# A change to a kernel

A Trainium2 kernel in raw Bass. Each change is traced through the code before it is run; then its result is given, and at the end why.

## The inputs

From the reference program:

~~~python
D_MODEL = 1024
BATCH = 1
SEQ = 512
DEPTH = 2
GRID_W = 64
EPS = 1e-6
A_HEADS = 8
A_KV_HEADS = 2
A_HEAD_DIM = 64
A_GROUP = A_HEADS // A_KV_HEADS
A_BLOCK = 128
ROPE_THETA = 10000.0
ROPE_FREQS = A_HEAD_DIM // 4
DN_HEADS = 8
DN_DK = 64
DN_DV = 64
DN_CONV_W = 5
DN_CHUNK = 64
D_FF = 2816
FFN_CONV_W = 3
N_BRANCH = 2
A_Q = A_HEADS * A_HEAD_DIM
A_KV = A_KV_HEADS * A_HEAD_DIM
DN_QK = DN_HEADS * DN_DK
DN_V = DN_HEADS * DN_DV
SPLIT_SIZES = (A_Q, A_KV, A_KV, DN_QK, DN_QK, DN_V, 2 * DN_HEADS, 2 * DN_HEADS, DN_V, N_BRANCH * D_MODEL)
N_IN = A_Q + 2 * A_KV + 2 * DN_QK + 2 * DN_V + 4 * DN_HEADS + N_BRANCH * D_MODEL
N_MEM = 256
HEAD_DIM = 128
RET_HEADS = D_MODEL // (2 * HEAD_DIM)
RET_DK = HEAD_DIM
RET_DV = HEAD_DIM
RET_CHUNK = 128
ROPE_BASE = 10000.0
HG_HEADS = D_MODEL // (2 * HEAD_DIM)
HG_DK = HEAD_DIM
HG_DV = HEAD_DIM
HG_CHUNK = 64
F_FLOOR = 1e-6
DSA_HEADS = D_MODEL // HEAD_DIM
DSA_HD = HEAD_DIM
DSA_BRANCHES = ((128, 1), (512, 4), (2048, 16))
def setup_inputs(seed=0):
    out = dict(first_inputs(seed))
    for name, value in second_inputs(seed + 1).items():
        if name != "x":
            out[name + "_2"] = value
    return out
def setup_inputs(seed=0):
    import zlib
    import numpy as np
    out = dict(_drawn_inputs(seed))
    spreads = {}
    factors = {'q_norm_g': 8.0,
     'k_norm_g': 8.0,
     'ev_ret_norm_g_2': 7.442,
     'ev_hg_norm_g_2': 7.356,
     'od_q_norm_g_2': 8.0,
     'od_k_norm_g_2': 8.0,
     'xa_norm_g_2': 8.0,
     'xa_mem_norm_g_2': 8.0,
     'xa_q_norm_g_2': 8.0,
     'xa_k_norm_g_2': 8.0,
     'ffn_conv_b_2': 8.0}
    for name, (base, spread) in spreads.items():
        noise = np.random.default_rng([zlib.crc32(name.encode()), seed]).standard_normal(out[name].shape)
        drawn = base * np.exp(spread * noise) if base else spread * noise
        out[name] = jnp.asarray(drawn.astype(out[name].dtype))
    for name, factor in factors.items():
        out[name] = (out[name] * factor).astype(out[name].dtype)
    return out
~~~

## The kernel

This version passes the check below. Parts that the changes do not touch are left out, as marked.

~~~python
from contextlib import ExitStack, contextmanager
import numpy as np
import concourse.bass as bass
from concourse import mybir
P = 128
D_MODEL, SEQ, DEPTH = 1024, 512, 2
KB = D_MODEL // P
NCH = SEQ // P
EPS = 1e-6
A_HEADS, A_KV, A_HD = 8, 2, 64
DN_HEADS, DN_D, DN_CONV_W = 8, 64, 5
D_FF = 2816
FB = D_FF // P
N_MEM, HD = 256, 128
EV_HEADS, OD_HEADS, XA_HEADS, XA_HD = 4, 8, 4, 256
REL_BUCKETS, REL_MAX_DIST = 32, 2048
LEVELS = [1, 2, 4, 8, 16, 32, 64]
TOEP_W = 640
SLOTS = 4
FFN_PARTS = (12, 10)
SLAB_TILES = max(KB, *FFN_PARTS)
def columns(spec):
    at, out = 0, {}
    for name, width in spec:
        out[name] = (at, width)
        at += width
    return out, at
PAR_SPEC = []
for _l in range(DEPTH):
    PAR_SPEC += [(f"mix_g{_l}", KB), (f"q_g{_l}", 1), (f"k_g{_l}", 1), (f"conv{_l}", 12 * DN_CONV_W),
                 (f"a_log{_l}", 1), (f"dt{_l}", 1), (f"dn_g{_l}", 1), (f"ffn_g{_l}", KB), (f"fconv{_l}", 2 * FB * 3)]
for _l in range(DEPTH):
    PAR_SPEC += [(f"mix2_g{_l}", KB), (f"xa_g{_l}", KB), (f"mem_g{_l}", KB), (f"xq_g{_l}", 2), (f"xk_g{_l}", 2),
                 (f"ffn2_g{_l}", KB), (f"gconv{_l}", FB * 3), (f"gbias{_l}", FB)]
PAR_SPEC += [("ret_g", EV_HEADS), ("hg_g", EV_HEADS), ("lb", 3 * EV_HEADS), ("oq_g", 1), ("ok_g", 1), ("rel", OD_HEADS)]
PAR, PAR_N = columns(PAR_SPEC)
CST, CST_N = columns([
    ("ident", P), ("ones", P), ("centre", P), ("half", P), ("grid_perm", P), ("rot_perm", P), ("tri_f", P), ("tri_b", P),
    ("lev_u", 7 * 64), ("rowpick", 16), ("pick2", 126), ("pick1", 127), ("zeta", EV_HEADS), ("cd", EV_HEADS), ("eps", 5)])
GRID, GRID_N = columns([("cosg", SEQ), ("sing", SEQ), ("bias_f", P), ("bias_b", P)])
EPS_MULT = [1.0, 64.0, 128.0, 256.0, 64 * EPS]
EVEN, EVEN_N = columns([("cosr", SEQ), ("sinr", SEQ), ("decay", EV_HEADS * P), ("xi", EV_HEADS * P)])
ODD, ODD_N = columns([("bucket", TOEP_W)])
def build(nc, w_k8, w_k12, w_k10, xT, memT, par, cst, even, odd, outT, scratch, gate_rows, x_rows):
    F, R = mybir.dt.float32, mybir.dt.float32r
    ALU, ACT, AX = mybir.AluOpType, mybir.ActivationFunctionType, mybir.AxisListType
    MUL, ADD, SUB = ALU.mult, ALU.add, ALU.subtract
    ctx = ExitStack()
    with ctx:
        def sb(name, shape, dtype=F):
            return ctx.enter_context(nc.sbuf_tensor(name, shape, dtype))
        def views(*parts):
            with ExitStack() as shared:
                return [shared.enter_context(nc.sbuf_tensor(name, [P, n], R)) for name, n in parts]
        def sem(name):
            return ctx.enter_context(nc.semaphore(name))
        X = sb("X", [P, KB * SEQ])
        H_LO, = views(("H_LO", KB * SEQ))
        H = sb("H", [P, KB * SEQ])
        W_LOS, = views(("W_LOS", SLOTS * SLAB_TILES * P))
        SLABS = sb("SLABS", [P, SLOTS * SLAB_TILES * P])
        W_LO, SLAB = ([t[:, s * SLAB_TILES * P:(s + 1) * SLAB_TILES * P] for s in range(SLOTS)] for t in (W_LOS, SLABS))
        ACT_HI, ACT_LO, H_LO2, H_HI = views(("ACT_HI", 12 * SEQ), ("ACT_LO", 12 * SEQ), ("H_LO2", KB * SEQ),
                                            ("H_HI", KB * SEQ))
        ARENA = sb("ARENA", [P, 40 * SEQ])
# ... lines 66 to 71 stand in the diff
        KTOK = sb("KTOK", [P, SEQ])
        ROWS_R, = views(("ROWS_R", SEQ))
        VTOK = sb("VTOK", [P, SEQ])
        W_HI = views(*((f"W_HI{s}", SLAB_TILES * P) for s in range(SLOTS)))
        WORK = sb("WORK", [P, 7168])
        SCAN = sb("SCAN", [P, 2 * SEQ])
        DX = sb("DX", [P, 2 * SEQ])
        FACTORS = sb("FACTORS", [P, SEQ])
        KR = sb("KR", [P, 4 * P], R)
        GTOK = sb("GTOK", [P, NCH * 48])
        COLS = sb("COLS", [P, 6 * 64])
        OUTER_PRODUCT = sb("OUTER_PRODUCT", [P, 256])
        KCOL = sb("KCOL", [P, 64])
        RSTD = sb("RSTD", [P, 64])
        STAT = sb("STAT", [P, 64])
        PSUM = ctx.enter_context(nc.psum_tensor("PSUM", [P, 8 * SEQ], F))
        BANK = [PSUM[:, b * SEQ:(b + 1) * SEQ] for b in range(8)]
        def A(i, n=SEQ):
            return ARENA[:, bass.ds(i * SEQ, n)]
        def blk(t, i, n=SEQ, w=SEQ):
            return t[:, bass.ds(i * w, n)]
        def C(name, j=0, n=None):
            a, w = CST[name]
            return CONST[:, a + j * P:a + j * P + (n or P)]
        def eps_col(m):
            return CONST[:, CST["eps"][0] + EPS_MULT.index(m):CST["eps"][0] + EPS_MULT.index(m) + 1]
        def G(name, j=0, w=1):
            return PARAM[:, bass.ds(j * 1 + PAR[name][0], w)]
        def tiles(ap, n):
            return ap.rearrange("p (n c) -> p n c", n=n)
        def spread(ap, n):
            return ap.unsqueeze(2).broadcast_to([ap.shape[0], ap.shape[1], n])
        def each(ap, n):
            return ap.unsqueeze(1).broadcast_to([ap.shape[0], n, ap.shape[1]])
        mm = nc.tensor.matmul
        par_in, x_in, mem_in, even_in, odd_in = (sem(n) for n in ("par_in", "x_in", "mem_in", "even_in", "odd_in"))
        slab_in = [sem(f"slab_in{s}") for s in range(SLOTS)]
        slab_split = [sem(f"slab_split{s}") for s in range(SLOTS)]
        h_hi, h_split = sem("h_hi"), sem("h_split")
        bank_full = [sem(f"bank_full{b}") for b in range(4)]
        bank_free = [sem(f"bank_free{b}") for b in range(4)]
        squares_added, out_done = sem("squares_added"), sem("out_done")
        sq_done, ss_done, rt_done = sem("sq_done"), sem("ss_done"), sem("rt_done")
        dve_step, act_step, pool_step = sem("dve_step"), sem("act_step"), sem("pool_step")
        tap_done, conv_done, silu_done, act_ready = (sem(n) for n in ("tap_done", "conv_done", "silu_done", "act_ready"))
        root_done, turned, rstd_ready, gain_psum = (sem(n) for n in ("root_done", "turned", "rstd_ready", "gain_psum"))
        model_sums, own_sums = sem("model_sums"), sem("own_sums")
        normed, rot_done, qk_ready, factors_ready = sem("normed"), sem("rot_done"), sem("qk_ready"), sem("factors_ready")
        tok_psum, tok_ready = sem("tok_psum"), sem("tok_ready")
        s_done, max_done, p_done, pn_done, pt_done, ptc_done, o_done, oc_done = (
            sem(n) for n in ("s_done", "max_done", "p_done", "pn_done", "pt_done", "ptc_done", "o_done", "oc_done"))
        mixed_ready = sem("mixed_ready")
        scaled, factor_rows = sem("scaled"), sem("factor_rows")
        dn = {n: sem("dn_" + n) for n in (
            "logit", "exps", "gates", "gtok_psum", "cum_psum", "gate_act", "cols", "cumx", "row_psum", "row_lo",
            "rows", "tok_psum", "ktok", "vtok", "pick_a", "pick_v", "diff", "decay", "scaled", "kk", "m", "qk", "gp", "gpe",
            "qd", "kd", "unit", "inv", "diag", "x32_psum", "x32", "t32_psum", "t32", "turn_psum", "turn", "x64_psum", "x64",
            "t64_psum", "t64", "ks", "r", "vn", "vz", "su", "s", "o", "oc", "oz", "zero", "squared", "square_sums", "square_roots")}
        bias_in, kr_ready, grid_in, mem_again = sem("bias_in"), sem("kr_ready"), sem("grid_in"), sem("mem_again")
        gate_out, gate_in = [sem(f"gate_out{i}") for i in range(4)], [sem(f"gate_in{i}") for i in range(4)]
        attn_gates, dn_gates = sem("attn_gates"), sem("delta_gates")
        ev = {n: sem("ev_" + n) for n in ("lb", "lbe")}
        od = {n: sem("od_" + n) for n in ("row_psum", "rowc", "rows_out", "band_even", "band_odd", "band_used")}
        block = ctx.enter_context(nc.Block())
        class Need:
            def __init__(self):
                self.seen, self.turn, self.per = {}, None, {}
            def __call__(self, s, n=1):
                k = s.name
                self.seen[k] = self.seen.get(k, 0) + n
                if self.turn is None:
                    return self.seen[k]
                if k not in self.per:
                    raise AssertionError(f"{k} is not counted in this loop")
                return self.turn * self.per[k] + self.seen[k]
            skip = __call__
            @contextmanager
            def loop(self, eng, count, per):
                self.per = {s.name: n for s, n in per.items()}
                start = {k: self.seen.get(k, 0) for k in self.per}
# ... lines 152 to 193 left out
        def gates_sp(sp, first, l):
            base = [need_sp.seen[bank_full[b].name] for b in range(2)]
            def store(k):
                i = (k - (GATES - SPILLED)) % 4
                sp.wait_ge(bank_free[k % 2], gate_used[l][k])
                sp.dma_start(gate_rows[k - (GATES - SPILLED)], STAGE[i]).then_inc(gate_out[i], 16)
# ... lines 200 to 221 left out
        def split_weights(pool, slabs, width=KB, first=None):
            need = need_pool
            def turn(count, first=None):
                for s in range(count):
# ... lines 226 to 233 left out
                    nc.gpsimd.tensor_tensor(lo, raw, hi.bitcast(F), SUB).then_inc(slab_split[s], 1)
# ... lines 235 to 356 left out
        def model_rows_pe(pe):
            pe.wait_ge(rstd_ready, need_pe(rstd_ready))
            for t in range(NCH):
                last = mm(tl(BANK[5], t), RSTD[:, t:t + 1].broadcast_to([P, P]), C("ident"), start=True, stop=True)
# ... lines 361 to 363 left out
        def h_lo_dve(dve, k, lo, hi, x=None):
            dve.wait_ge(h_hi, need_dve(h_hi))
            nc.vector.tensor_tensor(lo(k), x(k) if x else blk(H, k), hi(k).bitcast(F), SUB).then_inc(h_split, 1)
        def model_dve(dve, gain, hi, lo, add=True):
# ... lines 368 to 375 left out
            for k in range(KB):
# ... lines 377 to 383 left out
                nc.vector.scalar_tensor_tensor(lo(k), xb, G(gain, k), hi(k).bitcast(F), MUL, SUB).then_inc(h_split, 1)
# ... lines 385 to 449 left out
        def norms_pe(pe, *specs, gains=(0, 1), between=None, seed=None):
# ... lines 451 to 472 left out
            for b, (c, i, h) in enumerate(plan):
# ... lines 474 to 476 left out
                rows = P // w
                for t in range(c["n"] // P):
                    for hh in range(w):
                        last = mm(BANK[gains[b % 2]][hh * rows:(hh + 1) * rows, t * P:(t + 1) * P],
                                  rstd_col(specs, i, h * w + hh, t).broadcast_to([P, rows]), C("ident"), start=True, stop=True)
# ... lines 482 to 669 left out
        def gate_copy_act(act, k):
# ... lines 671 to 675 left out
            else:
                i = (k - (GATES - SPILLED)) % 4
                dst = STAGE[i]
                if k >= GATES - SPILLED + 4:
                    act.wait_ge(gate_out[i], 16 * (2 * delta_l[0] + 1))
# ... lines 681 to 797 left out
        def grid_dve(dve, l):
# ... lines 799 to 804 left out
            def rope(x, bank, tmp, rot, hi, lo):
# ... lines 806 to 813 left out
                nc.vector.tensor_tensor(lo, tmp, hi.bitcast(F), SUB).then_inc(qk_ready, 1)
# ... lines 815 to 854 left out
        PER_LAYER = dict(gate_act=5, squared=2, square_sums=10, square_roots=10, cumx=1, row_psum=1, row_lo=1, rows=1, tok_psum=4, ktok=4, vtok=4, pick_a=4, pick_v=4, diff=8,
                         decay=8, scaled=8, kk=8, m=8, qk=8, gp=8, gpe=8, qd=8, kd=4, unit=2, inv=5, diag=4, x32_psum=8, x32=8,
# ... lines 857 to 869 left out
        def tl(t, k):
            return t[:, k * P:(k + 1) * P]
# ... lines 872 to 879 left out
        def col(q, p, d, n, hh, p0=0, p1=P):
            c = q * 64 + n * 16 + d * 8 + 2 * p + hh
# ... lines 882 to 884 left out
        def pick_buffer(p, d, hh):
            if p < 2:
                return blk(W_LOS, 4 * p + 2 * d + hh)
            return blk(H_HI if d else H_LO2, 2 * p + hh)
        def half_rows(d, hh):
            return CONST[:, CST["rowpick"][0] + d * 8 + hh:CST["rowpick"][0] + d * 8 + hh + 1]
# ... lines 891 to 926 left out
        def delta_prep_act(act):
# ... lines 928 to 935 left out
            nc.scalar.activation(ROWS_R[:], G_ROWS[:], ACT.Copy).then_inc(dn["gate_act"], 1)
# ... lines 937 to 956 left out
            for d, tri in enumerate(("tri_f", "tri_b")):
                mm(tiles(G_SUMS[:, 0:64], NCH)[:, :, 8 * d:8 * d + 8], C(tri), g[d], start=True, stop=True)
                last = mm(tiles(G_SUMS[:, 64:128], NCH)[:, :, 8 * d:8 * d + 8], C("ones"), g[d], start=True, stop=True)
            last.then_inc(dn["cum_psum"], 1)
            tokens_pe(pe, 0)
            pe.wait_ge(*nth("cumx", 1))
            for n in range(NCH):
                last = mm(tl(G_ROWS, n), tl(DX, n), C("ident"), start=True, stop=True)
            last.then_inc(dn["row_psum"], 1)
            pe.wait_ge(oc_done, need(oc_done))
            tokens_pe(pe, 1)
        def delta_prep_dve(dve, l):
            need = need_dve
            dve.wait_ge(*nth("kroot", 1))
            nc.vector.tensor_tensor(KEY_FACTOR, KEY_NORM, KEY_NORM, MUL).then_inc(dve_step, 1)
            dve.wait_ge(dve_step, need(dve_step))
            nc.vector.reciprocal(KEY_FACTOR, KEY_FACTOR).then_inc(dve_step, 1)
            dve.wait_ge(dve_step, need(dve_step))
            dve.wait_ge(oc_done, need(oc_done, 4))
            dve.wait_ge(*nth("cum", 1))
            nc.vector.tensor_copy(DX[:, 0:SEQ].rearrange("p (n g r) -> p n g r", n=NCH, g=8),
                                  tiles(cols64(CUM), NCH).unsqueeze(2).broadcast_to([P, NCH, 8, 16])).then_inc(dn["cumx"], 1)
            nc.vector.tensor_tensor(by_head(BETA), tiles(GTOK[:], NCH)[:, :, 32:48].rearrange("p n (d h) -> p n d h", d=2),
                                    tiles(KEY_FACTOR, NCH).unsqueeze(2).broadcast_to([P, NCH, 2, 8]), MUL).then_inc(dve_step, 1)
            dve.wait_ge(*nth("cum_exp", 1))
            nc.vector.tensor_tensor(cols64(E_REST), G_SUMS[:, 64:128], cols64(CUM), SUB).then_inc(dn["cols"], 1)
            dve.wait_ge(dve_step, need(dve_step))
            nc.vector.tensor_scalar(cols64(NEG_BETA), cols64(BETA), -1.0, None, MUL).then_inc(dve_step, 1)
            nc.vector.tensor_scalar(cols64(NEG_EG), cols64(NEG_EG), -1.0, None, MUL).then_inc(dve_step, 1)
            dve.wait_ge(dve_step, need(dve_step, 2))
            dve.wait_ge(*nth("row_hi", 1))
            hi = ROWS_R[:].bitcast(F)
            nc.vector.tensor_scalar(BASE[64:96, :], hi[64:96, :], -1.0, None, MUL)
            nc.vector.tensor_tensor(BASE[96:128, :], hi[96:128, :], G_ROWS[96:128, :], SUB)
            nc.vector.tensor_tensor(ROWS_R[32:64, :], G_ROWS[32:64, :], hi[32:64, :], SUB).then_inc(dn["row_lo"], 1)
        QUERY_SQ = [scratch_unit(6), scratch_unit(7), SQ[:, 0:SEQ], SQ[:, SEQ:]]
        QUERY_ROWS = FACTORS[0:64, :]
        def y_norm(l):
            return norm_blocks(6, PAIRS, "half", 64 * EPS, 1.0 / DN_D, src=lambda p: BANK[p][:], ready=lambda p: nth("oz", p + 1),
                               sqs=[DX[:, 0:SEQ], DX[:, SEQ:]], root=VTOK[0:64, :])
        def first_blocks(d):
            return ((0, 1), (2, 3)) if d == 0 else ((1, 0), (3, 2))
        def first_half(d):
            return (0, 64) if d == 0 else (64, 0)
        INVERSE_ROWS, INVERSE_COLS, TURNED_IN, DIAG_BLOCKS = (1, 4), (2, 5), 3, (3, 4)
        def weights_there(l):
            return 80 if l else 32
        def x_there(l):
            return weights_there(l) + 16
        def early_bank(j):
            return 4 + j % 4
        def delta_act(act):
            need = need_act
            l = delta_l[0]
            def compact(d, p0, p1):
                act.wait_ge(*nth("m", 2 * p1 - 1 + d))
                for c in range(4):
                    last = nc.scalar.activation(tiles(COMPACT[d], 32)[32 * c:32 * c + 32, 8 * p0:8 * p1, :],
                                                tiles(MAT[d], 32)[32 * c:32 * c + 32, 8 * p0:8 * p1, 32 * c:32 * c + 32], ACT.Copy)
                return last
            def picks(p):
                for hh in range(2):
                    last = nc.scalar.activation(pick_buffer(p, 0, hh), BASE, ACT.Copy, scale=half_rows(0, 2 * p + hh))
                last.then_inc(dn["pick_a"], 1)
            def key_tokens(p):
                act.wait_ge(*nth("tok_psum", p + 1))
                if p == PAIRS - 1:
                    for i in (0, 1):
                        act.wait_ge(gate_out[i], 32 * (l + 1))
                nc.scalar.activation(KDEC_F[p], BANK[4 + 2 * (p % 2)][:], ACT.Copy).then_inc(dn["ktok"], 1)
            key_tokens(0)
            key_tokens(1)
            act.wait_ge(*nth("rows", 1))
            picks(0)
            picks(1)
            for p in range(PAIRS):
                for d in range(2):
                    act.wait_ge(*nth("diff", 2 * p + d + 1))
                    nc.scalar.activation(qkd(p, d), pair2(2 * d), ACT.Exp).then_inc(dn["decay"], 1)
                    if p == 0:
# ... lines 1037 to 1042 stand in the diff
            last.then_inc(dn["squared"], 1)
            compact(0, PAIRS - 1, PAIRS).then_inc(dn["diag"], 1)
            def keep(j):
                act.wait_ge(*nth(f"early{j}", 1))
                nc.scalar.activation(blk(X, j), BANK[early_bank(j)][:], ACT.Copy).then_inc(dn["square_roots"], 1)
            keep(0)
            for k in range(0, KB, 2):
                last = nc.scalar.activation(H[:, k * SEQ:(k + 2) * SEQ], H[:, k * SEQ:(k + 2) * SEQ], ACT.Sigmoid)
            last.then_inc(attn_gates, 1)
            for j in range(1, 4):
                keep(j)
            act.wait_ge(*nth("qsum", 1))
            nc.scalar.activation(QUERY_ROWS, BANK[0][0:64, :], ACT.Copy, scale=DN_D * DN_D * EPS).then_inc(dn["square_roots"], 1)
            compact(1, 0, PAIRS).then_inc(dn["diag"], 1)
            for j in range(4, KB):
                keep(j)
            for i in range(2 * PAIRS):
                p, d = i % PAIRS, 1 - i // PAIRS
                act.wait_ge(*nth("gp", i + 1))
                if d == 0 and p == 2:
                    act.wait_ge(*nth("m", 2 * PAIRS - 1))
                nc.scalar.activation(qdec(p, d), BANK[i % 4][:], ACT.Exp).then_inc(dn["gpe"], 1)
            for d in range(2):
                blocks, (h0, h1) = first_blocks(d), first_half(d)
                act.wait_ge(*nth("inv", INVERSE_COLS[d]))
                for c in range(4):
                    last = nc.scalar.activation(tiles(MAT[d], 32)[32 * c:32 * c + 32, :, 32 * c:32 * c + 32],
                                                tiles(TTC, 32)[32 * c:32 * c + 32], ACT.Copy)
                last.then_inc(dn["diag"], 1)
                for p in range(0, PAIRS, 2):
                    both = [(4 * d + q, 3 * (q % 2), q) for q in (p, p + 1)]
                    for u, b, q in both:
                        act.wait_ge(*nth("x32_psum", u + 1))
                        for c0, c1 in blocks:
                            last = nc.scalar.activation(X32[q % 2][32 * c1:32 * c1 + 32, :], BANK[b][32 * c1:32 * c1 + 32, 0:256], ACT.Copy)
                        last.then_inc(dn["x32"], 1)
                    for u, b, q in both:
                        act.wait_ge(*nth("t32_psum", u + 1))
                        for c0, c1 in blocks:
                            last = nc.scalar.activation(tiles(mat(q, d), 8)[32 * c0:32 * c0 + 32, :, 32 * c1:32 * c1 + 32],
                                                        tiles(BANK[b][:, 256:512], 8)[32 * c0:32 * c0 + 32], ACT.Copy)
                        last.then_inc(dn["t32"], 1)
                    for u, b, q in both:
                        act.wait_ge(*nth("turn_psum", u + 1))
                        if u < 2:
                            act.wait_ge(*nth("inv", TURNED_IN))
                        nc.scalar.activation(tiles(L64[q % 2], 8)[h0:h0 + 64], tiles(pair2(b + 1), 8)[h0:h0 + 64, :, h0:h0 + 64], ACT.Copy
                                             ).then_inc(dn["turn"], 1)
                    for u, b, q in both:
                        act.wait_ge(*nth("x64_psum", u + 1))
                        nc.scalar.activation(L64[q % 2][h1:h1 + 64, :], BANK[b][h1:h1 + 64, :], ACT.Copy).then_inc(dn["x64"], 1)
                    for u, b, q in both:
                        act.wait_ge(*nth("t64_psum", u + 1))
                        nc.scalar.activation(tiles(mat(q, d), 8)[h0:h0 + 64, :, h1:h1 + 64], tiles(BANK[b + 1], 8)[h0:h0 + 64], ACT.Copy
                                             ).then_inc(dn["t64"], 1)
            for g in range(2):
                for step in range(NCH):
                    for c in range(4):
                        p, d = 2 * g + c // 2, c % 2
                        n = step if d == 0 else NCH - 1 - step
                        act.wait_ge(*nth("vn", 16 * g + 4 * step + c + 1))
                        for hh in range(2):
                            last = nc.scalar.activation(VN_[c][:, hh * 64:hh * 64 + 64], BANK[4 + c][:, P + hh * 64:P + hh * 64 + 64],
                                                        ACT.Copy, scale=col(BETA, p, d, n, hh))
                        last.then_inc(dn["vz"], 1)
                act.wait_ge(*nth("o", g + 1))
                for p in (2 * g, 2 * g + 1):
                    nc.scalar.activation(A(6 + p), BANK[p][:], ACT.Copy, scale=G(f"dn_g{l}")).then_inc(dn["oc"], 1)
            norms_act(act, y_norm(l))
            norms_done(act)
        def delta_pe(pe):
            need = need_pe
            l = delta_l[0]
            pe.wait_ge(kr_ready, 1)
            def decays(p, d):
                pe.wait_ge(*nth("pick_v" if d else "pick_a", p + 1))
                if p:
                    pe.wait_ge(*nth("decay", 2 * (p - 1) + d + 1))
                for hh in range(2):
                    bank = BANK[2 * d + hh]
                    mm(tiles(bank, NCH), KR[:, 0:P], each(KR[:, (1 + d) * P:(2 + d) * P], NCH), start=True, stop=False,
                       skip_group_check=True)
                    for n in range(NCH):
                        last = mm(tl(bank, n), tl(pick_buffer(p, d, hh), n), tl(ROWS_R, n), start=False, stop=n == NCH - 1,
                                  skip_group_check=True)
                last.then_inc(dn["diff"], 1)
            def products(p, bank, first):
                for n in range(NCH):
                    for hh in range(2):
                        h0, h1 = 64 * hh, 64 * hh + 64
                        last = mm(tl(BANK[bank + hh], n), A(10 + p)[h0:h1, n * P:(n + 1) * P], A(first + p)[h0:h1, n * P:(n + 1) * P],
                                  start=True, stop=True)
                last.then_inc(dn["kk"], 1)
            def keys(p):
                if p >= 2:
                    pe.wait_ge(*nth("m", 2 * p - 2))
                else:
                    pe.wait_ge(*nth("ktok", p + 3))
                    pe.wait_ge(*nth("vtok", p + 3))
                products(p, 4 + 2 * (p % 2), 10)
            def queries(p):
                if p:
                    pe.wait_ge(*nth("qk", 2 * p))
                else:
                    pe.wait_ge(*nth(f"kept{KB - 1}", 1))
                products(p, 6, 6)
            def spread(i):
                p, d = i % PAIRS, 1 - i // PAIRS
                if i < PAIRS:
# ... lines 1152 to 1162 stand in the diff
            pe.wait_ge(*nth("cum_exp", 1))
            decays(0, 1)
            tokens_pe(pe, 2)
            tokens_pe(pe, 3)
            decays(1, 0)
            keys(0)
            decays(1, 1)
            keys(1)
            for p in range(2, PAIRS):
                decays(p, 0)
                decays(p, 1)
                keys(p)
            def early(j):
                if j < 4:
                    pe.wait_ge(*nth("m", 6 if j < 2 else 8))
                else:
                    pe.wait_ge(*nth(f"kept{j - 4}", 1))
                for k in range(4):
                    last = mm(BANK[early_bank(j)][:], tl(blk(X, j), k), A(k), start=k == 0, stop=k == 3)
                last.then_inc(dn["square_sums"], 1)
            pe.wait_ge(x_in, weights_there(l))
            for j in range(4):
                early(j)
            pe.wait_ge(*nth("decay", 2 * PAIRS))
            pe.wait_ge(*nth("qsq", 1))
            for p in range(PAIRS):
                last = mm(BANK[0][0:64, :], norm_pick(y_norm(l), 0, p), QUERY_SQ[p], start=p == 0, stop=p == PAIRS - 1)
            last.then_inc(dn["square_sums"], 1)
            for j in range(4, KB):
                early(j)
            pe.wait_ge(*nth("qrow", 1))
            for i in range(2 * PAIRS):
                spread(i)
            for d in range(2):
                blocks, (h0, h1) = first_blocks(d), first_half(d)
                if d:
                    queries(0)
                pe.wait_ge(*nth("inv", INVERSE_ROWS[d]))
                for p in range(0, PAIRS, 2):
                    both = [(4 * d + q, 3 * (q % 2), q) for q in (p, p + 1)]
                    for u, b, q in both:
                        if u == 0:
                            pe.wait_ge(*nth("gpe", 2 * PAIRS))
                        elif u == 1:
                            pe.wait_ge(*nth(f"kept{KB - 1}", 1))
                        elif q >= 2 or d:
                            pe.wait_ge(*nth("t64", u - 1))
                        for k in range(8):
                            for c0, c1 in blocks:
                                last = mm(tiles(BANK[b][:, 0:256], 8)[32 * c1:32 * c1 + 32, k, :],
                                          tl(mat(q, d), k)[32 * c0:32 * c0 + 32, 32 * c1:32 * c1 + 32],
                                          tiles(TMC, 32)[32 * c0:32 * c0 + 32, 8 * q + k, :], start=True, stop=True)
                        last.then_inc(dn["x32_psum"], 1)
                    for u, b, q in both:
                        pe.wait_ge(*nth("x32", u + 1))
                        if q == 0:
                            pe.wait_ge(*nth("inv", INVERSE_COLS[d]))
                        for k in range(8):
                            for c0, c1 in blocks:
                                last = mm(tiles(BANK[b][:, 256:512], 8)[32 * c0:32 * c0 + 32, k, :],
                                          tiles(X32[q % 2], 8)[32 * c1:32 * c1 + 32, k, :],
                                          tiles(TTC, 32)[32 * c1:32 * c1 + 32, 8 * q + k, :], start=True, stop=True)
                        last.then_inc(dn["t32_psum"], 1)
                    for u, b, q in both:
                        pe.wait_ge(*nth("diag", DIAG_BLOCKS[d]))
                        pe.wait_ge(*nth("t32", u + 1))
                        for k in range(8):
                            last = nc.tensor.transpose(tl(pair2(b + 1), k), tl(mat(q, d), k), C("ident"))
                        last.then_inc(dn["turn_psum"], 1)
                    if d:
                        queries(p + 1)
                    for u, b, q in both:
                        pe.wait_ge(*nth("turn", u + 1))
                        for k in range(8):
                            last = mm(tiles(BANK[b], 8)[h1:h1 + 64, k, :], tl(mat(q, d), k)[h0:h0 + 64, h1:h1 + 64],
                                      tiles(L64[q % 2], 8)[h0:h0 + 64, k, :], start=True, stop=True)
                        last.then_inc(dn["x64_psum"], 1)
                    for u, b, q in both:
                        pe.wait_ge(*nth("x64", u + 1))
                        for k in range(8):
# ... lines 1243 to 1252 left out
            for g in range(2):
# ... lines 1254 to 1256 left out
                for step in range(NCH):
# ... lines 1258 to 1262 left out
                    for c, p, d, n in order:
# ... lines 1264 to 1268 left out
                        for hh in range(2):
                            last = mm(BANK[4 + c][:, P + hh * 64:P + hh * 64 + 64], tl(mat(p, d), hh * NCH + n), rhs[:, hh * 64:hh * 64 + 64],
                                      start=True, stop=True)
                        last.then_inc(dn["vn"], 1)
                    for c, p, d, n in order:
# ... lines 1274 to 1276 left out
                        for hh in range(2):
                            last = mm(tl(BANK[p], n)[64 * hh:64 * hh + 64, :], VN_[c][:, hh * 64:hh * 64 + 64],
                                      tl(qkd(p, d), hh * NCH + n), start=False, stop=True, skip_group_check=True)
# ... lines 1280 to 1283 left out
        def delta_dve(dve, l):
            need = need_dve
            def values(p):
                dve.wait_ge(*nth("tok_psum", p + 1))
                by_row = KEY_NORM.rearrange("p (n h) -> p n h", n=NCH)[:, :, 2 * p:2 * p + 2].unsqueeze(3).broadcast_to([P, NCH, 2, 64])
# ... lines 1289 to 1291 left out
            def picks(p):
                for hh in range(2):
                    last = nc.vector.tensor_scalar(pick_buffer(p, 1, hh), BASE, half_rows(1, 2 * p + hh), None, MUL)
                last.then_inc(dn["pick_v"], 1)
            values(0)
            dve.wait_ge(*nth("rows", 1))
# ... lines 1298 to 1309 left out
            for d in range(2):
# ... lines 1311 to 1321 left out
                for k in range(31) if d == 0 else range(31, 0, -1):
                    r0, r1, c0, c1 = (k + 1, 32, 0, k + 1) if d == 0 else (0, k, k, 32)
                    rows, width = r1 - r0, c1 - c0
                    outer = OUTER[:, 0:rows * width].rearrange("p (i j) -> p i j", j=width)
                    nc.vector.tensor_tensor(outer, na[:, r0:r1, k:k + 1].broadcast_to([P, rows, width]),
                                            t[:, k:k + 1, c0:c1].broadcast_to([P, rows, width]), MUL).then_inc(dve_step, 1)
# ... lines 1328 to 1343 left out
            for g in range(2):
                for step in range(NCH):
                    if step:
                        for c in range(4):
# ... lines 1348 to 1350 left out
                            for hh in range(2):
                                c0, c1 = hh * 64, hh * 64 + 64
                                last = nc.vector.scalar_tensor_tensor(RR_[c][:, c0:c1], BANK[4 + c][:, c0:c1], col(NEG_EG, p, d, n, hh),
                                                                      tl(A(14 + p), n)[:, c0:c1], MUL, ADD)
                            last.then_inc(dn["r"], 1)
                    if step < NCH - 1:
                        for c in range(4):
# ... lines 1358 to 1362 left out
                            for hh in range(2):
                                h0, h1 = hh * 64, hh * 64 + 64
                                su, st = BANK[4 + c][h0:h1, 2 * P + h0:2 * P + h1], ST_[c][h0:h1, h0:h1]
                                if step:
                                    if hh == 0:
                                        dve.wait_ge(*nth("s", 12 * g + 4 * (step - 1) + c + 1))
                                    last = nc.vector.scalar_tensor_tensor(st, st, col(E_TOT, p, d, n, hh, h0, h1), su, MUL, ADD)
# ... lines 1370 to 1373 left out
        def delta_pool(pool):
# ... lines 1375 to 1379 left out
            nc.gpsimd.memset(ROWS_R[64:128, :].bitcast(F), 1.0).then_inc(dn["rows"], 1)
            for p in range(PAIRS):
                for d in range(2):
# ... lines 1383 to 1385 left out
                    nc.gpsimd.tensor_tensor(four(SCALED[d]), four(qkd(p, d)), pair_cols(NEG_BETA, p, d).unsqueeze(3).broadcast_to([P, 2, NCH, P]),
# ... lines 1387 to 1396 left out
            def key_decays(p):
                for d in (1, 0):
                    last = nc.gpsimd.tensor_tensor(kdec(p, d).rearrange("p (n h c) -> p n h c", n=NCH, h=2),
                                                   KDEC_F[p].rearrange("p (n h c) -> p n h c", n=NCH, h=2),
                                                   pair_cols(E_REST, p, d).rearrange("p h n -> p n h").unsqueeze(3).broadcast_to([P, NCH, 2, 64]),
# ... lines 1402 to 1405 left out
            for i in (2, 3):
                pool.wait_ge(gate_out[i], 32 * (delta_l[0] + 1))
# ... lines 1408 to 1434 left out
        def gates_back_sp(sp, l):
# ... lines 1436 to 1441 left out
            for i in range(4):
                sp.wait_ge(gate_out[i], 32 * (l + 1))
# ... lines 1444 to 1521 left out
        def ffn_dve(dve, stage, conv, bias, after=None):
# ... lines 1523 to 1529 left out
            for blocks in FFN_PARTS:
                with need.loop(dve, blocks // 2, per) as i:
                    for s in range(2):
# ... lines 1533 to 1561 left out
                        nc.vector.tensor_tensor(lo, UP[s][:], hi.bitcast(F), SUB).then_inc(act_ready, 1)
# ... lines 1563 to 1620 left out
        def lower_upper(t, b):
            v = t.rearrange("p (g two b) -> p g two b", two=2, b=b)
            return v[:, :, 0, :], v[:, :, 1, :], v[:, :, 0, b - 1:b].broadcast_to([P, HALF // b, b])
# ... lines 1624 to 1656 left out
        def mem_rows_pe(pe, l, bank):
            pe.wait_ge(*at("mrs", 0))
            for t in range(N_MEM // P):
                last = mm(BANK[bank][:, N_MEM + t * P:N_MEM + (t + 1) * P], MEM_RSTD[:, t:t + 1].broadcast_to([P, P]), C("ident"),
# ... lines 1661 to 1927 left out
        def even_dve(dve):
# ... lines 1929 to 1946 left out
            def diff(h, lv):
# ... lines 1948 to 1955 left out
                else:
                    c = tiles(CUM_H[h % 2], NCH)
                    nc.vector.tensor_tensor(tiles(out, NCH), c[:, :, P - 1:P].broadcast_to([P, NCH, P]), c, SUB).then_inc(mx["diff"], 1)
# ... lines 1959 to 2108 left out
        def rows_act(act):
# ... lines 2110 to 2112 left out
            act.dma_start(scratch.rearrange("h (p c) -> h p c", p=P), ROWS.unsqueeze(1).broadcast_to([OD_HEADS, P, TOEP_W])
# ... lines 2114 to 2185 left out
        def dsa_pe(pe):
# ... lines 2187 to 2199 left out
            def key_gains(h):
# ... lines 2201 to 2205 left out
                for t in range(NCH):
                    last = mm(tl(BANK[6 + h % 2], t), D_KRSTD[:, 4 * h + t:4 * h + t + 1].broadcast_to([P, P]), C("ident"), start=True, stop=True)
# ... lines 2208 to 2278 left out
        def dsa_dve(dve):
# ... lines 2280 to 2315 left out
            def out_lo(h):
                dve.wait_ge(h_hi, need(h_hi))
                nc.vector.tensor_tensor(mixed_lo(1)(h), D_OUT[h % 2][:], blk(ACT_HI, h).bitcast(F), SUB).then_inc(h_split, 1)
# ... lines 2319 to 2436 left out
        def xa_pe(pe, l):
# ... lines 2438 to 2452 left out
            def key_gains():
                pe.wait_ge(mx["kvc"], 16 * l + 16)
                pe.wait_ge(rstd_ready, need(rstd_ready))
                for h in range(XA_HEADS):
                    for t in range(N_MEM // P):
                        last = mm(tl(BANK[6 + h // 2], 2 * (h % 2) + t), KEY_RSTD[:, 2 * h + t:2 * h + t + 1].broadcast_to([P, P]), C("ident"),
# ... lines 2459 to 2524 left out
        def xa_dve(dve, l):
# ... lines 2526 to 2553 left out
            def out_lo(i):
                h, tp = i // 2, i % 2
                dve.wait_ge(h_hi, need(h_hi))
                last = nc.vector.tensor_tensor(attended_lo_part(h, tp), tiles(X_OUT[i % 2], 2), attended_hi_part(h, tp).bitcast(F), SUB)
# ... lines 2558 to 2752 left out
def constants():
# ... lines 2754 to 2775 left out
    out["rowpick"] = (i[:, None] % 32 == np.arange(16)[None, :])
# ... lines 2777 to 2882 left out
~~~

## The check

Each version is built for the chip and then run in the instruction-level simulator with its race detector on. The run must end, and the outputs must be finite and agree with the reference within bounds. A version can fail by a data race, a semaphore race, a deadlock, NaN or inf, wrong values, a read of memory that it has not written, or a refusal by the build. The simulator fills memory that was never written with NaN and refuses most reads of bytes that still belong to an earlier tile.

## Change 1, to the kernel above

~~~diff
--- before.py
+++ after.py
@@ -66,6 +66,7 @@
         CONST = sb("CONST", [P, CST_N])
         PARAM = sb("PARAM", [P, PAR_N])
         SQ = sb("SQ", [P, 2 * SEQ])
+        HEAD_PICKS, = views(("HEAD_PICKS", 2 * SEQ))
         RT = sb("RT", [P, 2 * SEQ])
         Q_HI0, K_HI0, Q_HI1 = views(("Q_HI0", SEQ), ("K_HI0", SEQ), ("Q_HI1", SEQ))
         QF, KF, VF = sb("QF", [P, SEQ]), sb("KF", [P, SEQ]), sb("VF", [P, SEQ])
@@ -1037,6 +1038,10 @@
                         key_tokens(2 + d)
                 if p + 2 < PAIRS:
                     picks(p + 2)
+            for i in (2, 3):
+                act.wait_ge(gate_out[i], 32 * (l + 1))
+            nc.scalar.activation(HEAD_PICKS[0:64, :].rearrange("p (h c) -> p h c", c=64),
+                                 C("rowpick", n=16)[0:64, :].unsqueeze(2).broadcast_to([64, 16, 64]), ACT.Copy)
             compact(0, 0, PAIRS - 1)
             for p in range(PAIRS):
                 last = nc.scalar.activation(QUERY_SQ[p], A(6 + p), ACT.Square)
@@ -1152,11 +1157,7 @@
                     pe.wait_ge(*nth("decay", 2 * PAIRS))
                 else:
                     pe.wait_ge(*nth("gpe", i - PAIRS + 1))
-                for hh in range(2):
-                    last = mm(BANK[i % 4][64 * hh:64 * hh + 64, :], half_rows(d, 2 * p + hh)[0:64, :].broadcast_to([64, 64]), rows[0:64, :],
-                              start=True, stop=True)
-                last.then_inc(dn["gp"], 1)
-            rows = ROWS_R[:].bitcast(F)
+                mm(BANK[i % 4][:], tl(HEAD_PICKS, 4 * d + p)[0:64, :], ROWS_R[0:64, :], start=True, stop=True).then_inc(dn["gp"], 1)
             pe.wait_ge(*nth("rows", 1))
             decays(0, 0)
             pe.wait_ge(dn["cols"], need(dn["cols"]))
~~~

### Trace

1. The diff, in order.
- Hunk 1 adds `HEAD_PICKS` through `views`, R dtype, [128, 1024], just before `RT`.
- Hunk 2, in `delta_act`, adds waits for `gate_out[2]` and `gate_out[3]` at 32*(l+1), then one ACT copy of `rowpick` into `HEAD_PICKS[0:64]`.
- Hunk 3, in `spread`, replaces two fp32 matmuls of 64 output rows by one R matmul of 128 rows, with one `gp` increment, and drops the local `rows`.

2. Space. `views` closes its inner ExitStack on return, so its bytes are released and the next `sb` takes them. The same pattern gives ACT_HI, ACT_LO, H_LO2 and H_HI 12+12+8+8 = 40 units under `ARENA` of 40*SEQ. So `HEAD_PICKS` lies under `RT`, both 1024 columns, 4 KiB per partition. The footprint does not grow.

3. Indices of the copy. The input is 16 columns of `rowpick` on partitions 0:64, broadcast to [64,16,64]; the output is 16*64 = 1024 columns. Head column h fills columns 64h..64h+63. `tl(HEAD_PICKS, 4*d+p)` starts at 128*(4d+p), which is h = 8d+2p, and its upper half is h = 8d+2p+1. The old operand was `half_rows(d, 2*p+hh)`, column 8d+2p+hh. At i=0, p=0, d=1: tile 4, columns 8 and 9. At i=3: tile 7, columns 14 and 15. At i=7, p=3, d=0: tile 3, columns 6 and 7. All agree, and output rows 64hh..64hh+63 agree too.

4. Values. Does dropping fp32 lose precision? `ROWS_R` rows 0:32 hold the rounded copy and rows 32:64 the rounded remainder, both written under the R name. `rowpick` is 1 where i%32 matches, so each output sums one hi and one lo with weight 1. The weights 0 and 1 survive rounding, so both summands go in with unit weight, as before.

5. Matmul shape. lhsT is [64,128], rhs is [64,512], output is one 512-column bank. Both operands are R and start at partition 0, and ACT wrote `HEAD_PICKS` under its R name. `start=True` covers the four quadrants that the two old matmuls covered. The output stays within one bank.

6. Order from ACT to PE. The copy has no increment. After it on ACT come `compact` and the squares, the last with `squared` += 1. PE waits for `qsq` before the query sums, which precede every `spread`. The mapping of `qsq` is left out, but that is the only reason for the wait. The Trainium skill's PSUM page states that ScalarE's queue is strict FIFO, and the increment sits on a later ACT engine instruction. The read therefore follows the write.

7. Bank reuse. `spread(0)` writes bank 0 after `qrow`. For i=4..7 the wait is `gpe` i-3, so the previous Exp of bank i%4 has finished. The count of `gp` stays 8 per layer, matching `gp=8`.

8. Can the new ACT waits hang? Each stage buffer gets two stores of 16 per layer, hence 32 and 64. ACT already waits for `gate_out[0]` and `[1]` at the same totals in `key_tokens(3)`, and the gate copies feeding the stores come earlier on ACT. No new cycle appears in the printed lines.

9. Leftover use of `rows`. The printed lines of `delta_pe` use it nowhere else; a few are left out.

10. Other users of the `RT` bytes. The new waits suggest that STAGE[2] and STAGE[3] lie there, so stores are finished before the overwrite. `delta_pool` waits for the same two semaphores after defining `key_decays`, which suggests that Pool later writes those stage bytes. If it does so before PE has read the picks, that is a race. The definitions of `STAGE` and `kdec`, and Pool's following lines, are left out. No printed line of the delta phase names `RT`; `QUERY_SQ` takes `SQ` and `y_norm` takes `DX` and `VTOK`. This stays open.

11. Second layer. The copy repeats after the gate stores of layer 1. PE's reads of layer 0 ended with its `gp` increments, and ACT waited for all eight before going on, so the rewrite is ordered after them.

12. Weighing. Indices, rounding, shape, counts and the write-to-read order all close. The riskiest access is the `HEAD_PICKS` write over `RT`: its read is closed by `qsq`, its old stores by `gate_out`, and only an unseen Pool write could break it. The forecast is a pass, with a data race as the alternative.

Verdict before the run: it passes the check (chance of passing: 63 in 100).

### Result

The version passed the check.

## Why change 1 passed

A near version failed with a data race:

~~~text
RaceCondition: Single-core race (core 0)
WRITE(HEAD_PICKS) without proper synchronization with prior op READ(RT) that updates gate_out3 to 32, but this WRITE only waited on gate_out3 >= 16. The prior op is SDMA packets on HWDGE queue of SP (qSPDynamicHW) engines 0,1,2,3,4,5,6,7,8,9,10,11,12,13,14,15 (#52 on engine 0).
Prior Instruction I-23882 :  SP DMACopy wait:S[bank_free1]>=15 out=[dt.float32@gate_rows_set+458752:[[512, 128], [1, 512]]] in=[dt.float32@RT_set+512:[[1024, 128], [1, 512]]] queue=qSPDynamicHW mode=Copy oob_is_err=True cce_op=AluOpType.bypass single_packet=False ant_dge_precooked=True  update:S[gate_out3]+=16
[cut]
~~~

From that version to this one:

~~~diff
--- before.py
+++ after.py
@@ -1039,4 +1039,6 @@
                 if p + 2 < PAIRS:
                     picks(p + 2)
+            for i in (2, 3):
+                act.wait_ge(gate_out[i], 32 * (l + 1))
             nc.scalar.activation(HEAD_PICKS[0:64, :].rearrange("p (h c) -> p h c", c=64),
                                  C("rowpick", n=16)[0:64, :].unsqueeze(2).broadcast_to([64, 16, 64]), ACT.Copy)
~~~

`HEAD_PICKS` comes from `views`, whose inner stack closes at once, so `RT` takes the same bytes. The most fragile place is ACT's write into `HEAD_PICKS[0:64]`, because stores to `gate_rows` still read `RT` there. The message prints one: SP's DMA with `in=[dt.float32@RT_set+512...]`, raising `gate_out3` to 32.

The near version lacks exactly the loop `for i in (2, 3): act.wait_ge(gate_out[i], 32 * (l + 1))`. There ACT had waited only for `gate_out3 >= 16`, which matches `16 * (2 * delta_l[0] + 1)` in `gate_copy_act` for layer 0. That covers the first store from the stage buffer, not the second. The rule comes from the message and from the Trainium skill's DMA page: a DMA has finished with its data only when its full increment has arrived. With two stores of 16 per layer, 32*(l+1) is the full count.

On the reading side, the matmul needs the ACT write finished. `last.then_inc(dn["squared"], 1)` stands on a later ACT instruction, and PE waits for `qsq` before any `spread`; that `qsq` maps to this increment is likely, its table being left out. The pick tiles agree: `4 * d + p` starts at head column 8d+2p.

On a chip. No chip run of this version is shown, and a pass in the simulator leaves that open.

The trace in hindsight. The forecast was right. Step 10 decided it: it read the new waits as guarding stage bytes under `RT`, a guess from left-out lines that the message confirms for `gate_out3` and `RT` columns 512 to 1023. For `gate_out[2]` the message names nothing. Step 10's doubt about a later Pool write is settled only for the simulator, which reported no race; its code is still left out. Step 6 rests on the left-out `qsq` mapping and step 9 on a few left-out lines. Steps 3, 7 and 8 recount correctly: tiles 4, 7 and 3, eight `gp` increments, 32 and 64.

To carry over. When a new buffer is laid over bytes that earlier DMAs still read, check that its first writer is ordered after the full count of every such DMA, here 32 per layer on both `gate_out[2]` and `gate_out[3]` and not the 16 of the previous reuse.
